# A change to a kernel

A Trainium2 kernel in raw Bass. Each change is traced through the code before it is run; then its result is given, and at the end why.

## The inputs

From the reference program:

~~~python
D_MODEL = 1024
BATCH = 1
SEQ = 512
DEPTH = 1
HEAD_DIM = 64
FOX_HEADS = 8
SWA_Q_HEADS = 8
SWA_KV_HEADS = 2
SWA_GROUP = SWA_Q_HEADS // SWA_KV_HEADS
WINDOW = 128
Q_BLOCK = 128
ROPE_THETA = 10000.0
D_FF = -(-8 * D_MODEL // (3 * 256)) * 256
DEEPNORM_ALPHA = (2 * DEPTH) ** 0.25
DEEPNORM_BETA = (8 * DEPTH) ** -0.25
LN_EPS = 1e-5
FOX_W = FOX_HEADS * HEAD_DIM
SWA_QW = SWA_Q_HEADS * HEAD_DIM
SWA_KVW = SWA_KV_HEADS * HEAD_DIM
IN_COLS = 3 * FOX_W + FOX_HEADS + SWA_QW + 2 * SWA_KVW + 2 * D_MODEL
kernel_name = "fox_swa_sink_gated_hybrid_deepnorm"
_drawn_inputs = setup_inputs
def setup_inputs(seed: int = 0) -> dict:
    key = jax.random.key(seed)
    ks = jax.random.split(key, 16)
    L = DEPTH
    nrm = jax.random.normal
    x = nrm(ks[0], (BATCH, SEQ, D_MODEL), jnp.float32)
    col_scale = jnp.concatenate([
        jnp.ones((2 * FOX_W,), jnp.float32),
        jnp.full((FOX_W,), DEEPNORM_BETA, jnp.float32),
        jnp.ones((FOX_HEADS + SWA_QW + SWA_KVW,), jnp.float32),
        jnp.full((SWA_KVW,), DEEPNORM_BETA, jnp.float32),
        jnp.ones((2 * D_MODEL,), jnp.float32)])
    w_in = nrm(ks[1], (L, D_MODEL, IN_COLS), jnp.float32) * (D_MODEL ** -0.5) * col_scale
    b_forget = 1.0 + 0.1 * nrm(ks[2], (L, FOX_HEADS), jnp.float32)
    attn_sinks = 0.5 * nrm(ks[3], (L, SWA_Q_HEADS), jnp.float32)
    w_o_fox = nrm(ks[4], (L, FOX_W, D_MODEL), jnp.float32) * (FOX_W ** -0.5)
    w_o_swa = nrm(ks[5], (L, SWA_QW, D_MODEL), jnp.float32) * (SWA_QW ** -0.5)
    w_out = nrm(ks[6], (L, D_MODEL, D_MODEL), jnp.float32) * (D_MODEL ** -0.5) * DEEPNORM_BETA
    ln1_g = 1.0 + 0.02 * nrm(ks[7], (L, D_MODEL), jnp.float32)
    ln1_b = 0.02 * nrm(ks[8], (L, D_MODEL), jnp.float32)
    w_gate = nrm(ks[9], (L, D_MODEL, D_FF), jnp.float32) * (D_MODEL ** -0.5)
    w_up = nrm(ks[10], (L, D_MODEL, D_FF), jnp.float32) * (D_MODEL ** -0.5)
    w_down = nrm(ks[11], (L, D_FF, D_MODEL), jnp.float32) * (D_FF ** -0.5) * DEEPNORM_BETA
    ln2_g = 1.0 + 0.02 * nrm(ks[12], (L, D_MODEL), jnp.float32)
    ln2_b = 0.02 * nrm(ks[13], (L, D_MODEL), jnp.float32)
    return {"x": x, "w_in": w_in, "b_forget": b_forget, "attn_sinks": attn_sinks,
            "w_o_fox": w_o_fox, "w_o_swa": w_o_swa, "w_out": w_out,
            "ln1_g": ln1_g, "ln1_b": ln1_b, "w_gate": w_gate, "w_up": w_up,
            "w_down": w_down, "ln2_g": ln2_g, "ln2_b": ln2_b}
def setup_inputs(seed=0):
    import zlib
    import numpy as np
    out = dict(_drawn_inputs(seed))
    spreads = {}
    factors = {'b_forget': 64.0,
     'attn_sinks': 31.676,
     'ln1_g': 2.756,
     'ln1_b': 2.87,
     'ln2_g': 8.362,
     'ln2_b': 7.942}
    for name, (base, spread) in spreads.items():
        noise = np.random.default_rng([zlib.crc32(name.encode()), seed]).standard_normal(out[name].shape)
        drawn = base * np.exp(spread * noise) if base else spread * noise
        out[name] = __import__('jax').numpy.asarray(drawn.astype(out[name].dtype))
    for name, factor in factors.items():
        out[name] = (out[name] * factor).astype(out[name].dtype)
    return out
~~~

## The kernel

This version passes the check below. Parts that the changes do not touch are left out, as marked.

~~~python
from contextlib import ExitStack
import numpy as np
import concourse.bass as bass
from concourse import mybir
ALU = mybir.AluOpType
ACT = mybir.ActivationFunctionType
F32 = mybir.dt.float32
F32R = mybir.dt.float32r
BF16 = mybir.dt.bfloat16
AX_X = mybir.AxisListType.X
P = 128
SEQ = 512
D = 1024
D_FF = 2816
HD = 64
HEADS = 8
# ... lines 17 to 20 left out
SCALE = 1.0 / HD ** 0.5
NEG = -1.0e30
TB = SEQ // P
KC = D // P
FT = D_FF // P
N_KS = 0
N_QS = (1, 2, 4, 5)
N_VF = 3
N_QF = 6
N_KF = 10
N_V = 14
N_G = 18
N_WO = 34
N_WOUT = 42
N_FF = 50
N_DN = N_FF + 2 * FT
SLABS = N_DN + FT
VF_W = KV_W + HEADS
FIRST = 4
RAW = 2
SPL = 4
# ... lines 42 to 47 stand in the diff
ROPE_BANKS = (7, 0, 6, 5, 1)
POOL_LO = (N_FF, N_FF + 1, N_FF + 2)
UNITS = 16
V_BANKS = (2, 3, 4, 7)
WOUT_BANKS = ((6, 7), (0, 1), (2, 3), (4, 5))
DN_BANKS = ((2, 3), (4, 5), (6, 7), (0, 1))
FF_BANKS = ((6, 7), (0, 1))
O_BANK = 1
def unit_step(a):
    return 6 + a if a < 8 else 19 + a - 8
def units_at(n, stage):
    return [a for a in range(UNITS) if unit_step(a) + stage == n]
def proj_bank(n):
    if n in ROPE_SLABS:
        return ROPE_BANKS[ROPE_SLABS.index(n)]
    if n < N_V:
        return 0 if n % 2 else 7
    return 1 if n >= 30 and n % 2 == 0 else 0
def score_regions(a):
    if a < 8:
        return [(2, 0, 128, 0, 0), (2, 128, 256, 0, 128), (3, 0, 256, 1, 384), (3, 256, 256, 2, 640)]
# ... lines 69 to 77 left out
def half(g):
    return slice(g * HD, (g + 1) * HD)
def unit_place(a):
    u = a % 8
    return u // 2, u % 2
def program(nc, xT, x, slabs, vf_slab, rope, sel, b_forget, sinks, ln1_g, ln1_b, ln2_g, ln2_b, out):
    ctx = ExitStack()
    with ctx:
        base = -(-nc.sbuf_base // 64) * 64
        def at(name, kb, shape, dt=F32):
            return nc.alloc_sbuf_tensor_at(name, shape, dt, offset=base + int(kb * 1024))
        def sem(name):
            return ctx.enter_context(nc.semaphore(name))
        xh = at("xh", 0, [P, KC, SEQ], F32R)
        xl = at("xl", 16, [P, KC, SEQ], F32R)
        mh = at("mh", 0, [P, KC, SEQ], F32R)
        ml = at("ml", 16, [P, KC, SEQ], F32R)
        ah = at("ah", 0, [P, SPL, SEQ], F32R)
        al = at("al", 8, [P, SPL, SEQ], F32R)
        sg = at("sg", 16, [P, 2, SEQ])
        ln2p = at("ln2p", 20, [P, 2, D])
        x_raw = at("x_raw", 32, [P, KC, SEQ])
        q_s = at("q_s", 32, [P, HEADS, SEQ], F32R)
# ... lines 101 to 107 stand in the diff
        hTh = at("hTh", 32, [P, KC, SEQ], F32R)
        hTl = at("hTl", 48, [P, KC, SEQ], F32R)
        kh_f = at("kh_f", 64, [P, HEADS, SEQ], F32R)
        kl_f = at("kl_f", 80, [P, 4, SEQ], F32R)
        q_f = at("q_f", 88, [P, HEADS, SEQ], F32R)
        v_f = at("v_f", 104, [P, TB, HEADS, 2 * HD], F32R)
        o_f = at("o_f", 88, [P, 4, 2, SEQ], F32R)
        o_s = at("o_s", 120, [P, 4, 2, SEQ], F32R)
        res = at("res", 64, [P, TB, D])
        ln1p = at("ln1p", 80, [P, 2, D])
        ffT = at("ffT", 88, [P, FT, SEQ])
        first_raw = at("first_raw", 104, [P, FIRST, KC * VF_W])
        tri = at("tri", 132, [P, P])
        ones = at("ones", 132.5, [P, P])
        stack = at("stack", 133, [P, TB, 64])
        prob = at("prob", 136, [P, 1280])
        pth = at("pth", 141, [P, 1280], F32R)
        ptl = at("ptl", 146, [P, 1280], F32R)
        mt1 = at("mt1", 136, [P, SEQ])
        mt2 = at("mt2", 138, [P, SEQ])
        mg = at("mg", 140, [P, 2, SEQ])
# ... lines 129 to 131 left out
        cs = at("cs", 191.5, [P, 2, SEQ])
        bias_r = at("bias_r", 191.5, [32, SEQ], F32R)
        bias_l32 = at("bias_l32", 193.5, [32, SEQ])
        bias_l = at("bias_l", 195.5, [32, 2, SEQ], F32R)
# ... lines 136 to 138 left out
        o_low = at("o_low", 200.75, [P, SEQ])
        o_sum = at("o_sum", 202.75, [P, SEQ])
        sel_sb = at("sel_sb", 204.75, [32, HEADS])
        bf_sb = at("bf_sb", 204.8125, [P, HEADS])
        sink_sb = at("sink_sb", 204.875, [P, HEADS])
        fg = at("fg", 205, [P, 10, TB * HEADS])
        c_hi = at("c_hi", 206.25, [P, TB * HEADS], F32R)
        nmax = at("nmax", 206.375, [P, 2, 4])
        smax = at("smax", 206.4375, [P, 2, 4])
        den = at("den", 206.5, [P, 2, 4])
        esink = at("esink", 206.5625, [P, 2, 4])
        rden = at("rden", 206.625, [P, 2, 4])
        stats = at("stats", 206.6875, [P, 2, 12])
        mv = at("mv", 206.8125, [P, 2, 2])
        rstd = at("rstd", 206.84375, [P, 2, 4])
        eps_sb = at("eps_sb", 206.90625, [P, 1])
        warm = at("warm", 206.9375, [P, 1])
        ps = ctx.enter_context(nc.psum_tensor("ps", [P, 8, 512], F32))
        x_landed = [sem(f"x_landed{c}") for c in range(KC)]
        part_landed = [sem(f"part_landed{k}") for k in range(4)]
        part_hi = sem("part_hi")
# ... lines 160 to 165 stand in the diff
        consts_made = sem("consts_made")
        x_hi = sem("x_hi")
        x_lo = sem("x_lo")
        hi_ready = sem("hi_ready")
        lo_ready = sem("lo_ready")
        slab_done = sem("slab_done")
        rope_rot = sem("rope_rot")
        rope_cos = sem("rope_cos")
        rope_sin = sem("rope_sin")
        rope_sum = sem("rope_sum")
        rope_hi = sem("rope_hi")
        rope_done = sem("rope_done")
        vs_taken = sem("vs_taken")
        qk_hi = sem("qk_hi")
        qk_taken = sem("qk_taken")
        v_hi = sem("v_hi")
        v_taken = sem("v_taken")
        gate_taken = sem("gate_taken")
        fg_dve = sem("fg_dve")
        fg_act = sem("fg_act")
        cum_done = sem("cum_done")
# ... lines 187 to 232 left out
        def raw_of(n):
            if n < FIRST:
                return first_raw[:, n, 0:width_of(n)]
            return raw[:, (n % RAW) * D:(n % RAW + 1) * D]
        def landed_count(n):
            return 16 * ((n - FIRST) // RAW + 1)
        def width_of(n):
            return KC * VF_W if n == N_VF else D
        block = ctx.enter_context(nc.Block())
        @block.sync
        def _(sp):
            def load(n):
                if n < FIRST:
                    src = vf_slab if n == N_VF else slabs[n]
                    sp.dma_start(first_raw[:, n, 0:width_of(n)], src).then_inc(first_landed[n], 16)
                else:
                    sp.dma_start(raw[:, (n % RAW) * D:(n % RAW + 1) * D], slabs[n - 1])\
                        .then_inc(slab_landed[n % RAW], 16)
            for c in range(KC):
                sp.dma_start(x_raw[:, c, :], xT[c]).then_inc(x_landed[c], 16)
                if c < 2:
# ... lines 254 to 259 stand in the diff
                for r in range(RAW):
                    n = FIRST + RAW + r
                    sp.wait_ge(lo_ready, i * RAW + (n - RAW + 1))
                    sp.dma_start(raw[:, (n % RAW) * D:(n % RAW + 1) * D],
                                 slabs[bass.ds(i * RAW + (n - 1), 1)].rearrange("a p n -> (a p) n"))\
                        .then_inc(slab_landed[n % RAW], 16)
            for t in range(TB):
                for half in range(2):
                    sp.wait_ge((ln_left, ln_right)[half], TB + t + 1)
                    cols = slice(512 * half, 512 * half + 512)
                    sp.dma_start(out[t * P:(t + 1) * P, cols], res[:, t, cols]).then_inc(out_landed, 16)
            sp.wait_ge(out_landed, 16 * 2 * TB)
        @block.gpsimd
        def _(pool):
            pool.memset(ident[:, :], 0.0).then_inc(consts_made, 1)
            pool.memset(ones[:, :], 1.0).then_inc(consts_made, 1)
            pool.memset(mask_b[:, :], 0.0).then_inc(consts_made, 1)
            pool.memset(stack[:, :, :], 1.0).then_inc(consts_made, 1)
            pool.wait_ge(consts_made, 4)
            pool.affine_select(out=ident[:, :], in_=ident[:, :], compare_op=ALU.not_equal, fill=1.0,
                               base=0, pattern=[[-1, P]], channel_multiplier=1).then_inc(consts_made, 1)
            pool.affine_select(out=tri[:, :], in_=ones[:, :], compare_op=ALU.is_ge, fill=0.0,
                               base=0, pattern=[[1, P]], channel_multiplier=-1).then_inc(consts_made, 1)
            pool.affine_select(out=mask_b[:, 0:P], in_=mask_b[:, 0:P], compare_op=ALU.is_gt, fill=NEG,
                               base=0, pattern=[[1, P]], channel_multiplier=-1).then_inc(consts_made, 1)
            pool.affine_select(out=mask_b[:, P:2 * P], in_=mask_b[:, P:2 * P], compare_op=ALU.is_ge, fill=NEG,
                               base=0, pattern=[[-1, P]], channel_multiplier=1).then_inc(consts_made, 1)
            pool.wait_ge(consts_made, 8)
# ... lines 288 to 301 stand in the diff
            pool.dma_start(ln1p[:, 0, :], ln1_g.partition_broadcast(P)).then_inc(res_landed, 16)
            pool.dma_start(ln1p[:, 1, :], ln1_b.partition_broadcast(P)).then_inc(res_landed, 16)
            def slab_lo(n):
                pool.wait_ge(hi_ready, n + 1)
                pool.wait_ge(lo_ready, n)
                pool.tensor_tensor(slot(sl, n), raw_of(n), slot(sh, n).bitcast(F32), ALU.subtract)\
                    .then_inc(lo_ready, 1)
            def reciprocal_root(k):
                v, _, r, y = (rstd[:, k % 2, q:q + 1] for q in range(4))
                pool.wait_ge(ln_var, k + 1)
                if k >= 2:
                    pool.wait_ge(ln_left, k - 1)
                pool.tensor_scalar(v, mv[:, k % 2, 1:2], LN_EPS, -0.5, ALU.add, ALU.mult).then_inc(ln_newton, 1)
                pool.wait_ge(ln_rec, k + 1)
                pool.wait_ge(ln_newton, 2 * k + 1)
                pool.tensor_scalar(y, r, v, r, ALU.mult, ALU.mult).then_inc(ln_newton, 1)
                pool.wait_ge(ln_newton, 2 * k + 2)
                pool.tensor_scalar(y, y, 1.5, r, ALU.add, ALU.mult).then_inc(ln_rstd, 1)
            def right_half(k):
                r = res[:, k % TB, D // 2:D]
                b = (ln1p, ln2p)[k // TB][:, 1, D // 2:D]
                pool.wait_ge(ln_scaled, k + 1)
                pool.tensor_tensor(r, r, b, ALU.add).then_inc(ln_right, 1)
# ... lines 325 to 342 left out
        def _(act):
            def slab_hi(n):
                if n < FIRST:
                    act.wait_ge(first_landed[n], 16)
                else:
                    act.wait_ge(slab_landed[n % RAW], landed_count(n))
                    act.wait_ge(slab_done, n - SPL + 1)
                act.activation(slot(sh, n, width_of(n)), raw_of(n), ACT.Copy).then_inc(hi_ready, 1)
            def rope_rotate(n, k):
                b = proj_bank(n)
                act.wait_ge(slab_done, n + 1)
                act.wait_ge(rope_cos, k + 1)
                if k:
                    act.wait_ge(rope_sin, k)
                else:
                    act.wait_ge(x_lo, KC)
                for q in range(4):
                    last = act.activation(rope2[32 * (q ^ 1):32 * (q ^ 1) + 32, :], ps[32 * q:32 * q + 32, b, :],
                                          ACT.Copy, scale=1.0 if n == N_KS else SCALE)
                last.then_inc(rope_rot, 1)
            def rope_split(n, k):
                act.wait_ge(rope_sum, k + 1)
# ... lines 365 to 375 stand in the diff
                if n == N_VF:
                    act.wait_ge(slab_done, n + 1)
                    act.wait_ge(fg_dve, 1)
                    for a in range(2):
                        last = act.activation(
                            v_s[:, 2 * a:2 * a + 2, :, 0:HD],
                            ps[:, 2 + a, 0:2 * VF_W].rearrange("p (b c) -> p b c", b=2)[:, :, 0:KV_W]
                            .rearrange("p b (g d) -> p b g d", g=2), ACT.Copy)
                    last.then_inc(v_hi, 1)
                elif N_QF <= n < N_KF:
                    act.wait_ge(slab_done, n + 1)
                    for g in range(2):
                        last = act.activation(q_f[half(g), 2 * (n - N_QF) + g, :], ps[half(g), b, :], ACT.Copy,
                                              scale=SCALE)
                    last.then_inc(qk_hi, 1)
                elif N_KF <= n < N_V:
                    act.wait_ge(slab_done, n + 1)
                    for g in range(2):
                        for dst in range(2):
                            last = act.activation(kh_f[half(dst), 2 * (n - N_KF) + g, :], ps[half(g), b, :], ACT.Copy)
                    last.then_inc(qk_hi, 1)
                elif n == N_G - 1:
                    act.wait_ge(slab_done, n + 1)
                    for t in range(TB):
                        act.activation(v_f[:, t, :, 0:HD], ps[:, V_BANKS[t], :].rearrange("p (h d) -> p h d", d=HD),
                                       ACT.Copy).then_inc(v_hi, 1)
                elif N_G <= n < N_WO:
                    act.wait_ge(slab_done, n + 1)
                    m, w = (n - N_G) // 2, (n - N_G) % 2
                    act.activation(gates[:, m, w, :], ps[:, b, :], ACT.Copy).then_inc(gate_taken, 1)
            def exps(a):
# ... lines 407 to 412 left out
                if a < 8:
                    j, g = unit_place(a)
                    h = j + 4 * g
                    act.activation(esink[:, b, :], nmax[:, b, :], ACT.Exp, bias=sink_sb[:, h:h + 1])
                for i, (bank, col, w, _, off) in enumerate(score_regions(a)):
                    last = act.activation(prob[:, off:off + w], ps[:, bank, col:col + w], ACT.Exp,
                                          bias=nmax[:, b, i:i + 1], accum_out=den[:, b, i:i + 1])
                last.then_inc(exp_done, 1)
            def take_probT(a):
# ... lines 422 to 424 left out
                for k, (bank, w) in enumerate(pt_parts(a)):
                    act.activation(pth[:, 512 * k:512 * k + w], ps[:, bank, 0:w], ACT.Copy).then_inc(probT_hi, 1)
            def take_o_low(a):
# ... lines 428 to 431 left out
                act.activation(o_low[half(g), :], ps[half(1), O_BANK, :], ACT.Copy).then_inc(o_low_done, 1)
            def take_o(a):
                j, g = unit_place(a)
                act.wait_ge(o_sum_done, a + 1)
                act.activation((o_s if a < 8 else o_f)[half(g), j, 0, :], o_sum[half(g), :], ACT.Copy)\
                    .then_inc(o_hi, 1)
            def rstd_root(k):
                act.wait_ge(ln_var, k + 1)
                if k == 0:
                    act.wait_ge(consts_made, 10)
                act.activation(rstd[:, k % 2, 1:2], mv[:, k % 2, 1:2], ACT.Sqrt, bias=eps_sb[:, :]).then_inc(ln_root, 1)
            def scale_right(k):
# ... lines 444 to 446 left out
                act.activation(r, r, ACT.Copy, scale=rstd[:, k % 2, 3:4]).then_inc(ln_scaled, 1)
            def h_hi(t):
                act.wait_ge(hT_done, t + 1)
                for half in range(2):
                    src = ps[:, WOUT_BANKS[t][half], :].rearrange("p (c q) -> p c q", c=4)
                    act.activation(hTh[:, 4 * half:4 * half + 4, t * P:(t + 1) * P], src, ACT.Copy)\
                        .then_inc(hT_hi, 1)
            def part_of_slab_hi(n, q):
                act.wait_ge(part_landed[2 * n + q], 16)
                act.activation(slot(sh, n)[:, PART[q]], raw_of(n)[:, PART[q]], ACT.Copy)\
                    .then_inc(hi_ready if q else part_hi, 1)
            for c in range(KC):
                act.wait_ge(x_landed[c], 16)
                act.activation(xh[:, c, :], x_raw[:, c, :], ACT.Copy).then_inc(x_hi, 1)
                if c < 2:
                    part_of_slab_hi(0, c)
            for q in range(2):
                part_of_slab_hi(1, q)
            for n in range(2, AHEAD + 1):
                slab_hi(n)
            for n in range(1, N_WOUT + KC - WOUT_TAIL + 1):
# ... lines 468 to 480 stand in the diff
                    take_probT(a)
                for a in units_at(n, 0):
                    exps(a)
                if n == N_QF:
                    rope_rotate(n - 1, len(ROPE_SLABS) - 1)
                for a in units_at(n, 2):
                    take_o(a)
                if N_WO <= n < N_WOUT:
                    m = n - N_WO
# ... lines 490 to 495 stand in the diff
                    m = n - 1 - N_WO
                    act.wait_ge(merge_sum, m + 1)
                    act.activation(mh[:, m, :], mg[:, m % 2, :], ACT.Copy).then_inc(merge_hi, 1)
            for k in range(2):
                rstd_root(k)
                scale_right(k)
            h_hi(0)
            rstd_root(2)
            slab_hi(N_FF)
            scale_right(2)
            slab_hi(N_FF + 1)
            h_hi(1)
            h_hi(2)
            slab_hi(N_FF + 2)
            rstd_root(3)
            scale_right(3)
            slab_hi(N_FF + 3)
            h_hi(3)
            def silu(f):
                act.wait_ge(slab_done, N_FF + 2 * f + 1)
                act.activation(sg[:, f % 2, :], ps[:, FF_BANKS[f % 2][0], :], ACT.Silu).then_inc(silu_done, 1)
# ... lines 517 to 520 left out
            for k in range(2):
                act.wait_ge(ff_done, k + 1)
                act.activation(ah[:, k, :], ffT[:, k, :], ACT.Copy).then_inc(a_hi, 1)
            with act.Fori(1, FT // 2) as i:
                for r in range(4):
# ... lines 526 to 533 left out
                    act.activation(slot(sh, m), raw_of(m), ACT.Copy).then_inc(hi_ready, 1)
            def down_step(i, r, slab, split):
                m = N_DN + r + AHEAD + 1
                if split:
# ... lines 538 to 540 left out
                    act.activation(ah[:, s:s + 1, :], ffT[:, bass.ds(i * 4 + (r + 2), 1), :], ACT.Copy)\
                        .then_inc(a_hi, 1)
                if slab:
                    act.wait_ge(slab_landed[m % RAW], i * (16 * 4 // RAW) + landed_count(m))
                    act.wait_ge(slab_done, i * 4 + (m - SPL + 1))
                    act.activation(slot(sh, m), raw_of(m), ACT.Copy).then_inc(hi_ready, 1)
            with act.Fori(0, 4) as i:
                for r in range(4):
                    down_step(i, r, True, True)
            for r in range(4):
                down_step(4, r, 16 + r + AHEAD + 1 < FT, 16 + r + 2 < FT)
            for t in range(TB):
                rstd_root(TB + t)
                if TB + t != LAST_LN:
                    scale_right(TB + t)
        @block.vector
        def _(dve):
            def slab_lo(n):
                dve.wait_ge(hi_ready, n + 1)
                w = width_of(n)
                dve.tensor_tensor(slot(sl, n, w), raw_of(n), slot(sh, n, w).bitcast(F32),
                                  ALU.subtract).then_inc(lo_ready, 1)
            def low(dst, src, hi):
                return dve.tensor_tensor(dst, src, hi.bitcast(F32), ALU.subtract)
# ... lines 565 to 588 stand in the diff
                if n == N_VF:
                    dve.wait_ge(v_hi, 1)
                    for a in range(2):
                        last = low(v_s[:, 2 * a:2 * a + 2, :, HD:2 * HD],
                                   ps[:, 2 + a, 0:2 * VF_W].rearrange("p (b c) -> p b c", b=2)[:, :, 0:KV_W]
                                   .rearrange("p b (g d) -> p b g d", g=2),
                                   v_s[:, 2 * a:2 * a + 2, :, 0:HD])
                    last.then_inc(vs_taken, 1)
                elif N_QF <= n < N_KF:
                    dve.wait_ge(qk_hi, n - N_QF + 1)
                    for g in range(2):
                        h = 2 * (n - N_QF) + g
                        last = dve.scalar_tensor_tensor(
                            out=q_f[half(1 - g), h, :], in0=ps[half(g), b, :], scalar=SCALE,
                            in1=q_f[half(g), h, :].bitcast(F32), op0=ALU.mult, op1=ALU.subtract)
                    last.then_inc(qk_taken, 1)
                elif N_KF <= n < N_V:
                    dve.wait_ge(qk_hi, n - N_QF + 1)
                    for g in range(2):
                        last = low(kl_f[half(g), n - N_KF, :], ps[half(g), b, :], kh_f[half(g), 2 * (n - N_KF) + g, :])
                    last.then_inc(qk_taken, 1)
                elif n == N_G - 1:
                    for t in range(TB):
                        dve.wait_ge(v_hi, t + 2)
                        low(v_f[:, t, :, HD:2 * HD], ps[:, V_BANKS[t], :].rearrange("p (h d) -> p h d", d=HD),
                            v_f[:, t, :, 0:HD]).then_inc(v_taken, 1)
            fgn = [0]
            def fg_step(ins):
                fgn[0] += 1
                ins.then_inc(fg_dve, 1)
                dve.wait_ge(fg_dve, fgn[0])
            def forget_gate_1():
                z, az, e, u, lnu = (fg[:, k, :] for k in range(5))
                dve.wait_ge(slab_done, N_VF + 1)
                logit = ps[:, 2:4, 0:2 * VF_W].rearrange("p a (b c) -> p a b c", b=2)[:, :, :, KV_W:VF_W]
                bf = bf_sb[:, :].unsqueeze(1).unsqueeze(1).broadcast_to([P, 2, 2, HEADS])
                fg_step(dve.tensor_tensor(z.rearrange("p (a b h) -> p a b h", a=2, b=2), logit, bf, ALU.add))
                fg_step(dve.tensor_scalar(az, z, -1.0, None, ALU.mult))
                fg_step(dve.tensor_tensor(az, z, az, ALU.max))
            def forget_gate_2():
                z, az, e, u, lnu, um, d, ru, mn, lf = (fg[:, k, :] for k in range(10))
                dve.wait_ge(fg_act, 1)
                fg_step(dve.tensor_scalar(u, e, 1.0, None, ALU.add))
                fg_step(dve.tensor_scalar(um, u, -1.0, None, ALU.add))
                fg_step(dve.tensor_tensor(d, e, um, ALU.subtract))
                fg_step(dve.reciprocal(ru, u))
                fg_step(dve.tensor_tensor(d, d, ru, ALU.mult))
                fg_step(dve.tensor_scalar(mn, z, 0.0, None, ALU.min))
                fg_step(dve.tensor_tensor(mn, mn, d, ALU.subtract))
                dve.wait_ge(fg_act, 2)
                fg_step(dve.tensor_tensor(lf, mn, lnu, ALU.subtract))
            def bias_stacks():
                dve.wait_ge(cum_done, 1)
                c_sb, c_lo = fg[:, 0, :], fg[:, 1, :]
                fg_step(dve.tensor_copy(c_sb, ps[:, 4, 0:TB * HEADS]))
                fg_step(dve.tensor_copy(c_hi[:, :], c_sb))
                fg_step(dve.tensor_tensor(c_lo, c_sb, c_hi[:, :].bitcast(F32), ALU.subtract))
                dve.wait_ge(consts_made, 4)
# ... lines 647 to 679 left out
            def normalise(a):
                b = a % 2
                dve.wait_ge(exp_done, a + 1)
                if a < 8:
                    dve.tensor_tensor(den[:, b, :], den[:, b, :], esink[:, b, :], ALU.add).then_inc(den_part, 1)
# ... lines 685 to 691 left out
            def take_probT(a):
                for k, (bank, w) in enumerate(pt_parts(a)):
                    dve.wait_ge(probT_hi, probT_parts_before(a) + k + 1)
                    last = low(ptl[:, 512 * k:512 * k + w], ps[:, bank, 0:w], pth[:, 512 * k:512 * k + w])
                last.then_inc(probT_taken, 1)
            def sum_o(a):
# ... lines 698 to 701 left out
                dve.tensor_tensor(o_sum[half(g), :], ps[half(0), O_BANK, :], o_low[half(g), :], ALU.add)\
                    .then_inc(o_sum_done, 1)
            def take_o(a):
                j, g = unit_place(a)
                dst = o_s if a < 8 else o_f
                dve.wait_ge(o_hi, a + 1)
                dve.wait_ge(o_sum_done, a + 1)
                low(dst[half(g), j, 1, :], o_sum[half(g), :], dst[half(g), j, 0, :]).then_inc(o_lo, 1)
            def merge(m):
# ... lines 711 to 721 left out
                dve.tensor_tensor(mg[:, m % 2, :], mt1[:, :], mt2[:, :], ALU.add).then_inc(merge_sum, 1)
# ... lines 723 to 731 left out
            def layer_norm(k):
# ... lines 733 to 743 left out
                def residual(q):
# ... lines 745 to 749 left out
                    return signal(dve.scalar_tensor_tensor(out=r, in0=r, scalar=ALPHA, in1=ps[:, banks[q], :],
                                                           op0=ALU.mult, op1=ALU.add))
# ... lines 752 to 777 left out
                for q in range(2 if k == LAST_LN else 1):
# ... lines 779 to 781 left out
                    dve.scalar_tensor_tensor(out=r, in0=r, scalar=rstd[:, s, 3:4], in1=params[:, 1, cols[q]],
                                             op0=ALU.mult, op1=ALU.add).then_inc(ln_right if q else ln_left, 1)
            def h_lo(t):
                tok = slice(t * P, (t + 1) * P)
                for q in range(2):
                    dve.wait_ge(hT_hi, 2 * t + q + 1)
                    src = ps[:, WOUT_BANKS[t][q], :].rearrange("p (c q) -> p c q", c=4)
                    last = low(hTl[:, 4 * q:4 * q + 4, tok], src, hTh[:, 4 * q:4 * q + 4, tok])
                last.then_inc(hT_ready, 1)
            def part_of_slab_lo(n, q):
                dve.wait_ge(hi_ready if q else part_hi, n + 1)
                low(slot(sl, n)[:, PART[q]], raw_of(n)[:, PART[q]], slot(sh, n)[:, PART[q]])\
                    .then_inc(lo_ready if q else part_lo, 1)
            for c in range(KC):
                dve.wait_ge(x_hi, c + 1)
                dve.tensor_tensor(xl[:, c, :], x_raw[:, c, :], xh[:, c, :].bitcast(F32), ALU.subtract)\
                    .then_inc(x_lo, 1)
                if c < 2:
                    part_of_slab_lo(0, c)
            for q in range(2):
                part_of_slab_lo(1, q)
            for n in range(2, AHEAD + 1):
                slab_lo(n)
# ... lines 805 to 814 stand in the diff
                for a in units_at(n, 0):
                    maxima(a)
                if n == N_QF:
# ... lines 818 to 826 stand in the diff
                        head_bias(a - 8)
                for a in units_at(n, 0):
                    normalise(a)
                for a in units_at(n, 2):
# ... lines 831 to 839 stand in the diff
                layer_norm(t)
            for t in range(3):
                h_lo(t)
            layer_norm(3)
            dve.wait_ge(lo_ready, N_FF + 3)
            slab_lo(N_FF + 3)
            h_lo(3)
            def hidden(f):
                dve.wait_ge(silu_done, f + 1)
                dve.wait_ge(slab_done, N_FF + 2 * f + 2)
                dve.tensor_tensor(ffT[:, f, :], sg[:, f, :], ps[:, FF_BANKS[f][1], :], ALU.mult).then_inc(ff_done, 1)
            for r in range(4):
                if r % 2:
                    hidden(r // 2)
                slab_lo(N_FF + r + 4)
            for k in range(2):
                dve.wait_ge(a_hi, k + 1)
                low(al[:, k, :], ffT[:, k, :], ah[:, k, :]).then_inc(a_lo, 1)
            with dve.Fori(1, FT // 2) as i:
                for r in range(4):
                    m = N_FF + r + AHEAD + 1
# ... lines 861 to 868 left out
                    low(slot(sl, m), raw_of(m), slot(sh, m)).then_inc(lo_ready, 1)
            def down_step(i, r, slab, split):
                m = N_DN + r + AHEAD + 1
                if split:
                    dve.wait_ge(a_hi, i * 4 + (r + 3))
                    s = (r + 2) % SPL
                    low(al[:, s:s + 1, :], ffT[:, bass.ds(i * 4 + (r + 2), 1), :], ah[:, s:s + 1, :])\
                        .then_inc(a_lo, 1)
                if slab:
                    dve.wait_ge(hi_ready, i * 4 + (m + 1))
                    low(slot(sl, m), raw_of(m), slot(sh, m)).then_inc(lo_ready, 1)
# ... lines 880 to 887 left out
        def _(pe):
            def mm3(dst, lh, ll, rh, rl, start, stop):
                pe.matmul(dst, lh, rh, start=start, stop=False)
                pe.matmul(dst, ll, rh, start=False, stop=False)
                return pe.matmul(dst, lh, rl, start=False, stop=stop)
# ... lines 893 to 895 left out
            def scores(a):
# ... lines 897 to 899 left out
                q, kh = (q_s[:, u, :], kh_s[:, g, :]) if a < 8 else (q_f[:, u, :], kh_f[:, u, :])
                kl = kl_s[half(g), :] if a < 8 else kl_f[half(g), j, :]
                if a == 0:
                    pe.wait_ge(vs_taken, 1)
                    pe.wait_ge(consts_made, 9)
# ... lines 905 to 909 left out
                if a < 8:
                    pe.wait_ge(rope_done, 2 + j)
# ... lines 912 to 914 left out
                for i, (bank, col, w, k0, _) in enumerate(regions):
                    pe.matmul(ps[:, bank, col:col + w], q[:, i * P:(i + 1) * P], kh[:, k0 * P:k0 * P + w],
                              start=bank not in seen, stop=False, skip_group_check=True)
                    seen.add(bank)
                for i, (bank, col, w, k0, _) in enumerate(regions):
                    pe.matmul(ps[:, bank, col:col + w], q[half(g), i * P:(i + 1) * P], kl[:, k0 * P:k0 * P + w],
# ... lines 921 to 958 left out
            def cumulative():
                pe.wait_ge(fg_dve, 11)
                pe.wait_ge(consts_made, 9)
                lf = fg[:, 9, :]
                for t in range(TB):
                    dst = ps[:, 4, t * HEADS:(t + 1) * HEADS]
                    for s in range(t):
                        pe.matmul(dst, ones[:, :], lf[:, s * HEADS:(s + 1) * HEADS], start=(s == 0), stop=False)
                    last = pe.matmul(dst, tri[:, :], lf[:, t * HEADS:(t + 1) * HEADS], start=(t == 0), stop=True)
                last.then_inc(cum_done, 1)
            def stacks():
                pe.wait_ge(fg_dve, 18)
# ... lines 971 to 995 left out
            def slab(n, between):
# ... lines 997 to 999 left out
                b = proj_bank(n)
                if n == N_VF:
                    for t in range(TB):
                        dst = ps[:, 2 + t // 2, (t % 2) * VF_W:(t % 2 + 1) * VF_W]
                        for c in range(KC):
                            tok = slice(t * P, (t + 1) * P)
                            last = mm3(dst, xh[:, c, tok], xl[:, c, tok], *cut(n, c * VF_W, (c + 1) * VF_W),
# ... lines 1007 to 1024 left out
                        if c == 2:
                            between()
                        last = mm3(ps[:, b, :], *cut(n, c * P, (c + 1) * P), xh[:, c, :], xl[:, c, :],
                                   start=(c == 0), stop=(c == KC - 1))
                else:
                    pe.wait_ge(o_lo, UNITS)
                    b = 2 + 2 * (n % 2)
                    for c in range(8):
                        o = o_f[:, c, :, :] if c < 4 else o_s[:, c - 4, :, :]
                        last = mm3(ps[:, b + c // 4, :], *cut(n, c * P, (c + 1) * P), o[:, 0, :], o[:, 1, :],
                                   start=(c % 4 == 0), stop=(c % 4 == 3))
                last.then_inc(slab_done, 1)
            def rows(n, c, lhs, bank, q, t, start, stop):
                return mm3(ps[:, bank, :], *lhs(c, t), *cut(n, 512 * q, 512 * q + 512), start=start, stop=stop)
            def merged(c, t):
                return mh[:, c, t * P:(t + 1) * P], ml[:, c, t * P:(t + 1) * P]
            def turn(n):
                for a in units_at(n, 1):
                    transposes(a)
            for n in range(N_WOUT):
                for a in units_at(n, 0):
# ... lines 1046 to 1054 stand in the diff
                end = first + count - 1
                for t in range(TB):
                    slabwise = t == 0 or (signal_slabs and t == TB - 1)
                    order = [(c, q) for c in range(first, end + 1) for q in range(2)]
                    if not slabwise:
                        order.sort(key=lambda cq: (cq[1], cq[0]))
                    for c, q in order:
                        if t == 0 and q == 0:
                            slab_wait(c)
                        if q == 0:
                            hook(t, c)
                        last = rows(n0 + c, c, lhs, banks[t][q], q, t, start=False, stop=(c == end))
                        if signal_slabs and t == TB - 1:
                            if q == 1:
                                last.then_inc(slab_done, 1)
                        elif c == end:
                            last.then_inc(block_done, 1)
            for c in range(KC - WOUT_TAIL):
                n = N_WOUT + c
                pe.wait_ge(lo_ready, n + 1)
                pe.wait_ge(merge_lo, c + 1)
# ... lines 1076 to 1113 left out
            for r in range(4):
                ff_slab(N_FF + r, r // 2, r % 2, slice(2 * P, SEQ), True)
            with pe.Fori(1, FT // 2) as i:
                for r in range(4):
# ... lines 1118 to 1121 left out
                    ff_slab(n, r // 2, r % 2, slice(0, SEQ), True)
# ... lines 1123 to 1146 left out
def rope_table():
    half = HD // 2
    freq = (np.float32(10000.0) ** (-np.arange(half, dtype=np.float32) / np.float32(half))).astype(np.float32)
    ang = (np.arange(SEQ, dtype=np.float32)[None, :] * freq[:, None]).astype(np.float32)
# ... lines 1151 to 1171 left out
def kernel(**inputs):
# ... lines 1173 to 1176 left out
    arrays = {
        "xT": np.ascontiguousarray(a["x"][0].T.reshape(KC, P, SEQ)),
# ... lines 1179 to 1181 left out
        "rope": rope_table(),
# ... lines 1183 to 1193 left out
    out = nc.dram_tensor("out_0", (SEQ, D), F32, kind="ExternalOutput").ap()
    program(nc, *args, out)
    r = run_bass_kernel_spmd(nc, [{f"in_{k}": v for k, v in arrays.items()}], core_ids=[0])
    return r.results[0]["out_0"].reshape(1, SEQ, D)
~~~

## The check

Each version is built for the chip and then run in the instruction-level simulator with its race detector on. The run must end, and the outputs must be finite and agree with the reference within bounds. A version can fail by a data race, a semaphore race, a deadlock, NaN or inf, wrong values, a read of memory that it has not written, or a refusal by the build. The simulator fills memory that was never written with NaN and refuses most reads of bytes that still belong to an earlier tile.

## Change 1, to the kernel above

~~~diff
--- before.py
+++ after.py
@@ -42,6 +42,7 @@
 AHEAD = SPL - 1
 PART = (slice(0, D // 2), slice(D // 2, D))
 LAST_LN = 2 * TB - 1
+N_CUM = 10
 WOUT_TAIL = 4
 DN_TAIL = 4
 ROPE_SLABS = (N_KS, *N_QS)
@@ -101,7 +102,7 @@
         kh_s = at("kh_s", 48, [P, 2, SEQ], F32R)
         kl_s = at("kl_s", 52, [P, SEQ], F32R)
         v_s = at("v_s", 54, [P, TB, 2, 2 * HD], F32R)
-        rope1 = at("rope1", 58, [P, SEQ])
+        rope1 = [at("rope1_even", 58, [P, SEQ]), at("rope1_odd", 146, [P, SEQ])]
         rope2 = at("rope2", 60, [P, SEQ])
         rope3 = at("rope3", 62, [P, SEQ])
         gates = at("gates", 32, [P, KC, 2, SEQ])
@@ -160,6 +161,7 @@
         part_lo = sem("part_lo")
         first_landed = {n: sem(f"first_landed{n}") for n in range(2, FIRST)}
         slab_landed = [sem(f"slab_landed{r}") for r in range(RAW)]
+        cs_landed = sem("cs_landed")
         small_landed = sem("small_landed")
         res_landed = sem("res_landed")
         ln2_landed = sem("ln2_landed")
@@ -254,6 +256,7 @@
                     sp.dma_start(first_raw[:, 0, PART[c]], slabs[0][:, PART[c]]).then_inc(part_landed[c], 16)
             for q in range(2):
                 sp.dma_start(first_raw[:, 1, PART[q]], slabs[1][:, PART[q]]).then_inc(part_landed[2 + q], 16)
+            sp.dma_start(cs[:, :, :], rope).then_inc(cs_landed, 16)
             for n in range(2, FIRST + RAW):
                 load(n)
             with sp.Fori(0, (SLABS - FIRST - RAW) // RAW) as i:
@@ -288,14 +291,15 @@
             pool.tensor_copy(ident_b[:, :], ident[:, :]).then_inc(consts_made, 1)
             pool.memset(eps_sb[:, :], LN_EPS).then_inc(consts_made, 1)
             pool.wait_ge(x_landed[KC - 1], 16)
-            pool.dma_start(cs[:, :, :], rope).then_inc(small_landed, 16)
             pool.dma_start(sel_sb[:, :], sel).then_inc(small_landed, 16)
             pool.dma_start(bf_sb[:, :], b_forget.partition_broadcast(P)).then_inc(small_landed, 16)
             pool.dma_start(sink_sb[:, :], sinks.partition_broadcast(P)).then_inc(small_landed, 16)
             for k in range(len(ROPE_SLABS)):
                 pool.wait_ge(rope_rot, k + 1)
                 if k == 0:
-                    pool.wait_ge(small_landed, 64)
+                    pool.wait_ge(cs_landed, 16)
+                else:
+                    pool.wait_ge(rope_sum, k)
                 pool.tensor_tensor(rope3[:, :], rope2[:, :], cs[:, 1, :], ALU.mult).then_inc(rope_sin, 1)
             pool.wait_ge(pv_done, UNITS)
             pool.dma_start(res[:, :, :], x.rearrange("(t p) d -> p t d", p=P)).then_inc(res_landed, 16)
@@ -365,11 +369,11 @@
                 if n == N_KS:
                     for g in range(2):
                         for dst in range(2):
-                            last = act.activation(kh_s[half(dst), g, :], rope1[half(g), :], ACT.Copy)
+                            last = act.activation(kh_s[half(dst), g, :], rope1[k % 2][half(g), :], ACT.Copy)
                 else:
                     j = N_QS.index(n)
                     for g in range(2):
-                        last = act.activation(q_s[half(g), 2 * j + g, :], rope1[half(g), :], ACT.Copy)
+                        last = act.activation(q_s[half(g), 2 * j + g, :], rope1[k % 2][half(g), :], ACT.Copy)
                 last.then_inc(rope_hi, 1)
             def take(n):
                 b = proj_bank(n)
@@ -468,13 +472,6 @@
                 if n - 1 in ROPE_SLABS and n < N_QF:
                     rope_rotate(n - 1, ROPE_SLABS.index(n - 1))
                 take(n - 1)
-                if n == N_VF + 2:
-                    act.wait_ge(fg_dve, 3)
-                    act.activation(fg[:, 2, :], fg[:, 1, :], ACT.Exp, scale=-1.0).then_inc(fg_act, 1)
-                    act.wait_ge(fg_dve, 4)
-                    act.activation(fg[:, 4, :], fg[:, 3, :], ACT.Ln).then_inc(fg_act, 1)
-                if n == N_QF - 1:
-                    act.activation(warm[:, :], eps_sb[:, :], ACT.Exp)
                 for a in units_at(n, 2):
                     take_o_low(a)
                 for a in units_at(n, 1):
@@ -490,6 +487,13 @@
                     act.wait_ge(gate_taken, 2 * m + 2)
                     act.activation(gates[:, m, :, :], gates[:, m, :, :], ACT.Sigmoid).then_inc(gate_sig, 1)
                 slab_hi(n + AHEAD)
+                if n == N_VF + 1:
+                    act.wait_ge(fg_dve, 3)
+                    act.activation(fg[:, 2, :], fg[:, 1, :], ACT.Exp, scale=-1.0).then_inc(fg_act, 1)
+                    act.wait_ge(fg_dve, 4)
+                    act.activation(fg[:, 4, :], fg[:, 3, :], ACT.Ln).then_inc(fg_act, 1)
+                    act.wait_ge(consts_made, 10)
+                    act.activation(warm[:, :], eps_sb[:, :], ACT.Exp)
                 if n - 1 in ROPE_SLABS:
                     rope_split(n - 1, ROPE_SLABS.index(n - 1))
                 if N_WO < n <= N_WOUT:
@@ -565,24 +569,25 @@
             def rope_cosine(n, k):
                 dve.wait_ge(slab_done, n + 1)
                 if k == 0:
-                    dve.wait_ge(small_landed, 64)
-                else:
-                    dve.wait_ge(rope_done, k)
-                dve.scalar_tensor_tensor(out=rope1[:, :], in0=ps[:, proj_bank(n), :],
+                    dve.wait_ge(cs_landed, 16)
+                if k >= 2:
+                    dve.wait_ge(rope_done, k - 1)
+                dve.scalar_tensor_tensor(out=rope1[k % 2][:, :], in0=ps[:, proj_bank(n), :],
                                          scalar=1.0 if n == N_KS else SCALE, in1=cs[:, 0, :],
                                          op0=ALU.mult, op1=ALU.mult).then_inc(rope_cos, 1)
-            def rope_finish(n, k):
+            def rope_add(k):
                 dve.wait_ge(rope_sin, k + 1)
                 dve.wait_ge(rope_cos, k + 1)
-                dve.tensor_tensor(rope1[:, :], rope1[:, :], rope3[:, :], ALU.add).then_inc(rope_sum, 1)
+                dve.tensor_tensor(rope1[k % 2][:, :], rope1[k % 2][:, :], rope3[:, :], ALU.add).then_inc(rope_sum, 1)
+            def rope_low(n, k):
                 dve.wait_ge(rope_sum, k + 1)
                 dve.wait_ge(rope_hi, k + 1)
                 for g in range(2):
                     if n == N_KS:
-                        last = low(kl_s[half(g), :], rope1[half(g), :], kh_s[half(g), g, :])
+                        last = low(kl_s[half(g), :], rope1[k % 2][half(g), :], kh_s[half(g), g, :])
                     else:
                         h = 2 * N_QS.index(n) + g
-                        last = low(q_s[half(1 - g), h, :], rope1[half(g), :], q_s[half(g), h, :])
+                        last = low(q_s[half(1 - g), h, :], rope1[k % 2][half(g), :], q_s[half(g), h, :])
                 last.then_inc(rope_done, 1)
             def take(n):
                 b = proj_bank(n)
@@ -805,10 +810,10 @@
             for n in range(1, N_WOUT + KC - WOUT_TAIL + 1):
                 if n - 1 in ROPE_SLABS and n < N_QF:
                     rope_cosine(n - 1, ROPE_SLABS.index(n - 1))
+                if n - 2 in ROPE_SLABS:
+                    rope_low(n - 2, ROPE_SLABS.index(n - 2))
                 if n == N_VF + 1:
                     forget_gate_1()
-                if n == N_VF + 2:
-                    forget_gate_2()
                 take(n - 1)
                 for a in units_at(n, 2):
                     sum_o(a)
@@ -818,9 +823,9 @@
                     rope_cosine(n - 1, len(ROPE_SLABS) - 1)
                 for a in units_at(n, 1):
                     take_probT(a)
-                if n == N_QF:
+                if n == N_CUM:
                     bias_stacks()
-                if n == N_QF + 1:
+                if n == N_CUM + 1:
                     take_stacks()
                 for a in units_at(n + 1, 0):
                     if a >= 8:
@@ -831,9 +836,11 @@
                     take_o(a)
                 if N_WO < n <= N_WOUT:
                     merge(n - 1 - N_WO)
+                if n - 1 in ROPE_SLABS:
+                    rope_add(ROPE_SLABS.index(n - 1))
                 slab_lo(n + AHEAD)
-                if n - 1 in ROPE_SLABS:
-                    rope_finish(n - 1, ROPE_SLABS.index(n - 1))
+                if n == N_VF + 1:
+                    forget_gate_2()
                 if N_WO < n <= N_WOUT:
                     merge_low(n - 1 - N_WO)
             for t in range(3):
@@ -1046,9 +1053,9 @@
                     scores(a)
                 for a in units_at(n, 2):
                     values(a)
-                if n == N_QF:
+                if n == N_CUM:
                     cumulative()
-                if n == N_QF + 1:
+                if n == N_CUM + 1:
                     stacks()
                 slab(n, lambda: turn(n))
             def by_blocks(n0, first, count, lhs, banks, slab_wait, hook, signal_slabs):
~~~

### Trace

1. The diff, in order.
- `N_CUM = 10` is a new constant.
- `rope1` becomes a list: `rope1_even` at 58 KiB and `rope1_odd` at 146 KiB, 2 KiB each.
- New semaphore `cs_landed`. The `cs` load moves from the gpsimd queue to sync.
- On gpsimd, `small_landed` loses one of its four increments. The `small_landed` 64 wait becomes `cs_landed` 16, and for k>0 there is a `rope_sum` k wait.
- ACT: the rope splits use `rope1[k % 2]`. Exp/Ln move from n=5 to n=4 after `slab_hi`, and the warm Exp joins them with a `consts_made` 10 wait.
- DVE: `rope_cosine` waits `cs_landed` and `rope_done` k-1. `rope_finish` splits into `rope_add` and `rope_low`, the latter one step later. `forget_gate_2` moves to the end of n=4. `bias_stacks`/`take_stacks` move to n=10 and 11.
- PE: `cumulative`/`stacks` move to n=10 and 11.

2. Does `rope1_odd` (146 to 148) collide with a live tile? `ptl` covers 146 to 151. Odd k are 1 and 3, for slabs 1 and 4. The last read of k=3 is `rope_low(4, 3)` on DVE at n=6, and the ACT read at n=5 is behind its `rope_hi` wait. Unit 0 has `unit_step` 6, so its `take_probT` writes `ptl` at n=7 on the same DVE queue, after the `probT_hi` wait. `first_raw` ends at 104 + 4·1088·4/1024 = 121. `prob` and `pth` end at 146. The tiles of lines 129 to 131 are not printed, but `ptl` already lives at these bytes. Nothing printed collides.

3. Is reuse of each rope buffer ordered? k=2 rewrites even after `rope_done` 1, which is `rope_low` of k=0. k=3 waits for 2 and k=4 for 3. `rope3`: gpsimd at k waits `rope_sum` k, so the add of k-1 has read it. `rope2`: ACT waits `rope_sin` k before rewriting. `rope_add` waits both `rope_sin` and `rope_cos` k+1. All reuse is covered by printed waits.

4. Can the split rope cycle? At DVE n=1: cosine k=0, add k=0 (needs ACT rotate, then gpsimd), `slab_lo(4)`. ACT n=1: rotate, `slab_hi(4)`, split (needs `rope_sum` 1). DVE n=2: cosine k=1, then `rope_low` k=0 needs `rope_hi` 1 from ACT n=1. At n=6, `rope_low(4, 3)` needs ACT's split at n=5, then `maxima(0)`, then cosine k=4. ACT n=6 runs `exps(0)`, then rotate k=4. At n=7, `rope_low(5, 4)` needs ACT's split of n=6. Unit 0's scores wait `rope_done` 2, reached at DVE n=3; unit 6's need 5, reached at n=7, before step 12. There is no cycle.

5. Do the forget-gate counts hold at n=4? `forget_gate_1` gives `fg_dve` 1 to 3. ACT `take(3)` waits 1, gives `v_hi`, then `slab_hi(7)`, then waits 3 and makes `fg_act` 1. DVE passes `take(3)` and `slab_lo(7)` (its `hi_ready` 8 comes from that `slab_hi`), then `forget_gate_2` waits `fg_act` 1, makes 4, and ACT does Ln. The last count is 3+8 = 11, which `cumulative` awaits; gpsimd reaches `consts_made` 10 without help. These counts agree.

6. Is bank 4 free at n=10? Printed users before slab 14 are `cumulative` and the DVE copy; scores of units 0 to 7 use banks 2 and 3. `pt_parts` and the body of `stacks` are not printed, so its banks cannot be decided here. `cs` shares bytes with `bias_r` and `bias_l32`, but its last read, the k=4 product, is at n=6.

7. `cs` itself: sync writes it and increments `cs_landed` to 16. DVE k=0 and gpsimd k=0 both wait 16 before reading. Later reads on those queues follow these waits. Covered.

8. What else did the removed `small_landed` 64 waits cover? The four increments were `cs`, `sel_sb`, `bf_sb` and `sink_sb`. In the old code, DVE waited 64 at its first `rope_cosine`, so every later DVE read of `bf_sb` was behind that. The remaining increments total 48, and no printed line waits on them now.

9. Follow `bf_sb`. Written by `pool.dma_start(bf_sb[:, :], b_forget.partition_broadcast(P)).then_inc(small_landed, 16)`. Read in `forget_gate_1` by `fg_step(dve.tensor_tensor(z..., logit, bf, ALU.add))`. The only wait in that function before the read is `dve.wait_ge(slab_done, N_VF + 1)`. Could an earlier DVE wait order it? The DVE waits up to n=4 are `x_hi`, `part_hi`, `hi_ready`, `slab_done`, `cs_landed`, `rope_done`, `rope_sin`, `rope_cos`, `rope_sum` and `rope_hi`. None is raised by that DMA.

10. Could order come through gpsimd? It issues the three DMAs and then does its rope product, which DVE sees as `rope_sin`. That shows the DMA was issued, not that it landed: the Trainium skill's DMA page makes the full completion count of 16 the sign that data has landed, and says placing work on one queue is no substitute. Through ACT: its `slab_hi`, rotate, split and `take` waits do not name `small_landed`. Through PE: slabs 0 to 3 run before the read; lines 997 to 999 and 1007 to 1024 are not printed, but no matmul operand in the printed slab code is a small tile.

11. `sink_sb` on ACT in `exps(a)` has the same exposure unless lines 407 to 412 hold a wait; a hidden wait for 64 would instead stall, since 48 is the new total. `sel_sb`'s reader is not printed. The `bf_sb` read is at n=4, ahead of unit 0 at n=6, so it is met first either way.

12. Weighing. The rope split, aliasing and counts close. The `bf_sb` read by DVE has no printed order after the DMA that writes it, on any schedule. The simulator may deliver the bytes in time, yet with the race detector on an unordered write and read of one tile should be reported. A read of unwritten bytes is a less likely face of the same fault, and a hidden 64 wait a later one. The forecast is a data race on `bf_sb`.

Verdict before the run: it fails with a data race (chance of passing: 6 in 100).

### Result

The version failed with a data race.

~~~text
RaceCondition: Single-core race (core 0)
READ(bf_sb_101) without proper synchronization with prior op WRITE(bf_sb_101) that updates small_landed to 32, but this READ only waited on small_landed >= 0. The prior op is SDMA packets on SWDGE queue 0 (qPoolDynamic) engines 0,1,2,3,4,5,6,7,8,9,10,11,12,13,14,15 (#1 on engine 0).
Prior Instruction I-199 :  PL DMACopy out=[dt.float32@bf_sb_101_set:[[8, 128], [1, 8]]] in=[dt.float32@in_b_forget_set:[[0, 128], [1, 8]]] queue=qPoolDynamic mode=Copy oob_is_err=True cce_op=AluOpType.bypass single_packet=False ant_dge_precooked=False  update:S[small_landed]+=16
Current Instruction I-1204 : DVE TensorTensor wait:S[slab_done]>=4 out=[dt.float32@fg_103_set:[[320, 128], [1, 32]]] in=[dt.float32@ps_set+1152:[[4096, 128], [512, 2], [136, 2], [1, 8]], dt.float32@bf_sb_101_set:[[8, 128], [0, 2], [0, 2], [1, 8]]] op=AluOpType.add  update:S[fg_dve]++1
~~~

## Trying a fix

Step 9 found this fault. In the message, I-199 is the `b_forget` load that brings `small_landed` to 32, and I-1204 is the add in `forget_gate_1`, held only by `slab_done` 4. A repair must make DVE wait for all three remaining loads, 48, before that add.

~~~diff
--- before.py
+++ after.py
@@ -626,4 +626,5 @@
                 z, az, e, u, lnu = (fg[:, k, :] for k in range(5))
                 dve.wait_ge(slab_done, N_VF + 1)
+                dve.wait_ge(small_landed, 48)
                 logit = ps[:, 2:4, 0:2 * VF_W].rearrange("p a (b c) -> p a b c", b=2)[:, :, :, KV_W:VF_W]
                 bf = bf_sb[:, :].unsqueeze(1).unsqueeze(1).broadcast_to([P, 2, 2, HEADS])
~~~

Three increments of 16 reach 48 and need nothing from DVE, so the new wait ends. ACT's `take` of slab 3 awaits `fg_dve` 1 and so follows it, which covers `sink_sb` in `exps`; `cumulative` awaits `fg_dve` 11, which likely covers `sel_sb` too. The remaining risks are a left-out wait for 64, and bank 4 at n=10, whose other users are partly left out. A pass is likely. Chance of passing: 85 in 100.

The patched version passed the check.

The run confirms that the wait for 48 ends and orders the `bf_sb` read; the patched version was not run on a chip. It cures the fault and gives up no part of the change. "A repair must make DVE wait for all three" is too strong: a semaphore of its own for the `bf_sb` load, awaited at 16, would also order the `bf_sb` read. The cover of `sel_sb` was a guess at left-out lines.

## Why change 1 failed

Before the change, `dve.wait_ge(small_landed, 64)` in the first `rope_cosine` counted all four Pool loads, so a wait placed for the rope table also protected `bf_sb` later on the same queue. The deciding rule comes from the Trainium skill's DMA page: only the full completion count shows that data has landed. With three loads on one semaphore, a count of 32 could be met by mixed completions. A chip has no other order either, so it could add stale bytes, though the load is issued before the add.

The trace in hindsight. Steps 8 to 10 decided it, and they hold: the lost wait, the single `slab_done` wait, and issue on gpsimd not being landing. Step 11's question of a hidden wait for 64 is settled, since the patched version ran to the end with a total of 48. Whether left-out lines order `sink_sb` in the failing version was not shown, as the run stopped at `bf_sb`. In the patched version the printed lines order it: ACT's `take` awaits `fg_dve` 1, which DVE raises after the new wait. Steps 2 and 6 left unprinted tiles and `pt_parts` open; the pass shows no clash there in the simulator.

To carry over. When a wait for the total of several loads is replaced or removed, list every buffer that total covered and find, for each, a remaining wait, direct or through another engine, that orders its first use on each engine.
